# A change to a kernel

A Trainium2 kernel in Tile for eight cores. Each change is traced through the code before it is run; then its result is given, and at the end why.

## The inputs

From the reference program:

~~~python
D_MODEL = 1024
BATCH = 1
SEQ = 1024
DEPTH = 1
D_MIX = D_MODEL
D_HGRN = D_MIX // 2
HGRN_HEAD_DIM = 128
HGRN_HEADS = D_HGRN // HGRN_HEAD_DIM
HGRN_CHUNK = 64
D_RG = D_MIX - D_HGRN
RG_BLOCKS = 8
RG_BLOCK_DIM = D_RG // RG_BLOCKS
CONV_WIDTH = 4
RG_C = 8.0
D_IN = 4 * D_HGRN + 2 * D_RG
N_GROUPS = 4
EXPERTS_PER_GROUP = 8
N_EXPERTS = N_GROUPS * EXPERTS_PER_GROUP
TOP_K = 2
D_EXPERT = D_MODEL // 2
MOE_BLOCK = 256
EPS = 1e-6
kernel_name = "hybrid_hgrn2_rglru_hmoe_block"
_drawn_inputs = setup_float32
def setup_float32(seed: int = 0) -> dict:
    key = jax.random.key(0)
    ks = jax.random.split(key, 28)
    f32 = jnp.float32
    def nrm(k, shape, fan_in):
        return jax.random.normal(k, shape, f32) * (fan_in ** -0.5)
    def gain(k, n):
        return 1.0 + 0.05 * jax.random.normal(k, (DEPTH, n), f32)
    def small(k, shape):
        return 0.01 * jax.random.normal(k, shape, f32)
    u = jax.random.uniform(ks[17], (DEPTH, D_RG), f32, minval=0.9, maxval=0.999)
    s = u ** (1.0 / RG_C)
    rg_lambda = jnp.log(s) - jnp.log1p(-s)
    return {
        "x": jax.random.normal(ks[0], (BATCH, SEQ, D_MODEL), f32),
        "c": jax.random.normal(ks[1], (BATCH, D_MODEL), f32),
        "w_ada": 0.5 * nrm(ks[2], (DEPTH, D_MODEL, 6 * D_MODEL), D_MODEL),
        "b_ada": small(ks[3], (DEPTH, 6 * D_MODEL)),
        "g_pre_mix": gain(ks[4], D_MODEL),
        "g_post_mix": gain(ks[5], D_MODEL),
        "g_pre_ffn": gain(ks[6], D_MODEL),
        "g_post_ffn": gain(ks[7], D_MODEL),
        "w_in": nrm(ks[8], (DEPTH, D_MODEL, D_IN), D_MODEL),
        "hgrn_gamma": jax.random.normal(ks[9], (DEPTH + 1, D_HGRN), f32),
        "hgrn_norm_g": gain(ks[10], D_HGRN),
        "conv_w": nrm(ks[11], (DEPTH, CONV_WIDTH, D_RG), CONV_WIDTH),
        "conv_b": small(ks[12], (DEPTH, D_RG)),
        "rg_w_r": nrm(ks[13], (DEPTH, RG_BLOCKS, RG_BLOCK_DIM, RG_BLOCK_DIM), RG_BLOCK_DIM),
        "rg_b_r": small(ks[14], (DEPTH, D_RG)),
        "rg_w_i": nrm(ks[15], (DEPTH, RG_BLOCKS, RG_BLOCK_DIM, RG_BLOCK_DIM), RG_BLOCK_DIM),
        "rg_b_i": small(ks[16], (DEPTH, D_RG)),
        "rg_lambda": rg_lambda,
        "rg_norm_g": gain(ks[18], D_RG),
        "w_out": nrm(ks[19], (DEPTH, D_MIX, D_MODEL), D_MIX),
        "w_router_group": nrm(ks[20], (DEPTH, D_MODEL, N_GROUPS), D_MODEL),
        "b_router_group": small(ks[21], (DEPTH, N_GROUPS)),
        "w_router_expert": nrm(ks[22], (DEPTH, D_MODEL, N_EXPERTS), D_MODEL),
        "b_router_expert": small(ks[23], (DEPTH, N_EXPERTS)),
        "w1": nrm(ks[24], (DEPTH, N_EXPERTS, D_MODEL, D_EXPERT), D_MODEL),
        "w3": nrm(ks[25], (DEPTH, N_EXPERTS, D_MODEL, D_EXPERT), D_MODEL),
        "w2": nrm(ks[26], (DEPTH, N_EXPERTS, D_EXPERT, D_MODEL), D_EXPERT),
    }
def setup_float32(seed=0):
    import zlib
    import numpy as np
    out = dict(_drawn_inputs(seed))
    spreads = {}
    factors = {'g_post_ffn': 4.133, 'rg_b_r': 8.0, 'rg_b_i': 8.0, 'b_router_group': 6.279}
    for name, (base, spread) in spreads.items():
        noise = np.random.default_rng([zlib.crc32(name.encode()), seed]).standard_normal(out[name].shape)
        drawn = base * np.exp(spread * noise) if base else spread * noise
        out[name] = __import__('jax').numpy.asarray(drawn.astype(out[name].dtype))
    for name, factor in factors.items():
        out[name] = (out[name] * factor).astype(out[name].dtype)
    return out
def setup_inputs():
    return {k: jnp.asarray(v).astype(jnp.bfloat16) for k, v in setup_float32(0).items()}
~~~

## The kernel

This version passes the check below. Parts that the changes do not touch are left out, as marked.

~~~python
import ml_dtypes
import numpy as np
import concourse.bass as bass
import concourse.tile as tile
from concourse import mybir
from concourse.replica_groups import get_cc_xor_peer_info
DT = mybir.dt
F32, F16, BF16 = DT.float32, DT.float16, DT.bfloat16
I32, U32, U16 = DT.int32, DT.uint32, DT.uint16
A = mybir.AluOpType
AF = mybir.ActivationFunctionType
AX = mybir.AxisListType
ET = mybir.EngineType
GROUPS = [list(range(8))]
EPS = 1e-6
NJ = 8
DEPTH = 3
def input_shard_spec():
    c = ("core_a", "core_b", "hbm")
    return {
        "c": (None, c),
        "w_ada": (None, c, None),
        "w1": (None, c, None, None),
        "w3": (None, c, None, None),
        "w2": (None, c, None, None),
    }
# ... lines 27 to 46 left out
def kernel(tc, ins, outs):
    nc = tc.nc
    V, S, P, T = nc.vector, nc.scalar, nc.gpsimd, nc.tensor
# ... lines 50 to 59 left out
    yds = [nc.dram_tensor(f"yd{n}", [1152, 512], BF16) for n in range(2)]
    hrows = nc.dram_tensor("hrows", [1024, 1024], BF16)
    def gather_all(dst, src, pattern):
        with tc.collective(replica_groups=GROUPS, shared_outs=[dst], sems=1) as cc:
            inc = cc.remote_dma_broadcast_einops(dst, src, remote_sem=cc.sems[0], repeat=pattern)
            cc.wait_inc(cc.sems[0], inc, acquire=[dst])
            return cc.triggers[-1]
    chain = []
    def order(inst, prev):
        tc.add_manual_dep(inst.ins, prev.ins.name,
                          mybir.DependencyInfo(mybir.DependencyClass.NoSync, mybir.DependencyReason.DATA), reason="order")
    def after(inst, prev):
        tc.add_manual_dep(inst.ins, prev.ins.name,
                          mybir.DependencyInfo(mybir.DependencyClass.Sync, mybir.DependencyReason.DATA), reason="order")
    def link(ins_):
        d = 1 if len(chain) < 3 else DEPTH
        if len(chain) >= d:
            after(ins_, chain[-d])
        chain.append(ins_)
    def bulk(dst, src, split=2):
        n = dst.shape[1] // split
        for i in range(split):
            link(nc.sync.dma_start(out=dst[:, i * n : (i + 1) * n, :], in_=src[:, i * n : (i + 1) * n, :]))
# ... lines 83 to 85 left out
    with kp_g as kp, wp_g as wp, pp_g as pp:
        def bank(name):
            return pp.tile([128, 512], F32, tag="b1", name=name, bufs=8)
        def w8(name):
            return wp.tile([128, 8, 512], BF16, tag="w8", name=name)
        def warm(n):
            wb = bank("warm")
            for _ in range(n):
                T.matmul(wb[:], zt[:, 0:128], zt[:, 0:512], start=True, stop=True)
        def kview(ap):
            return ap.rearrange("(k p) n -> p k n", p=128)
        def row_view(ap):
            return ap.flatten().rearrange("(k p) -> k p", p=128)
        mx_g = tc.sbuf_pool(name="mx", bufs=1)
        ms_g = tc.manual_schedule(engines={ET.PE, ET.Activation, ET.DVE, ET.Pool, ET.SP})
        with mx_g as cp, ms_g:
            zt = kp.tile([128, 1024], BF16, name="zt")
# ... lines 103 to 105 left out
            vecs = {"a": cp.tile([56, 128], BF16, name="vecA"), "b": cp.tile([36, 128], BF16, name="vecB"),
                    "c": cp.tile([36, 128], BF16, name="vecC")}
            def vload(key, ap, n, eng, t):
                rows[key] = (t, nr[t])
                eng.dma_start(out=vecs[t][nr[t] : nr[t] + n, :], in_=ap)
                nr[t] += n
            x_bf = kp.tile([128, 1024], BF16, name="x_bf")
            xh_bf = cp.tile([3, 1024], BF16, name="xh_bf")
            c_bf = cp.tile([128, 1], BF16, name="c_bf")
            cst = kp.tile([128, 304], F32, name="cst")
            ctab = kp.tile([128, 16], F32, name="ctab")
            wadaA = cp.tile([128, 2048], BF16, name="wadaA", tag="wm")
# ... lines 118 to 128 left out
            def load_win(blk):
                win[blk] = w8(f"win{blk}")
                bulk(win[blk], winv[:, :, blk * 512 : (blk + 1) * 512])
# ... lines 132 to 141 left out
            def yzero(c):
                link(nc.sync.dma_start(out=yds[c % 2][(c // 2) * 512 : (c // 2 + 1) * 512, :].rearrange("(c p) d -> p c d", p=128),
                                       in_=zt[:, 0:512].unsqueeze(1).to_broadcast([128, 4, 512])))
# ... lines 145 to 151 left out
            def f_major(t):
                return t[:].rearrange("p a b -> p (a b)").rearrange("p (f d) -> p f d", f=4)
# ... lines 154 to 170 left out
            ones = kp.tile([128, 128], F32, name="ones")
            P.memset(ones[:], 1.0)
            zeros = cp.tile([128, 128], F32, name="zeros")
            P.memset(zeros[:], 0.0)
            ones16 = kp.tile([128, 128], F16, name="ones16")
            P.memset(ones16[:], 1.0)
            ident = cst[:, 0:128]
            st = kp.tile([128, 16], F32, name="st")
            mhalf = kp.tile([128, 1], F32, name="mhalf")
            P.memset(mhalf[:], -0.5)
            epst = cst[:, 169:170]
            def srnorm(dst, ssq, n):
                S.activation(dst, ssq, AF.Sqrt, scale=1.0 / n, bias=epst)
                V.reciprocal(dst, dst)
            def preload(func, dep):
                S.activation(st[0:1, 15:16], dep, func, scale=0.0)
            def rnorm(dst, ssq, n):
                V.tensor_scalar(dst, ssq, n * EPS, None, A.add)
                P.tensor_tensor(dst, dst, mhalf[0 : dst.shape[0], :], A.pow)
            def col(key, i=0, n=1):
                tt, r = rows[key]
                return cols[tt][:, r + i : r + i + n]
            cols = {}
            def build_cols(t, prev=None):
                n = nr[t]
                vf = cp.tile([n, 128], F32, name=f"vf{t}")
                vi = V.tensor_copy(vf[:], vecs[t][:])
                if prev is not None:
                    order(vi, prev)
                vps = bank(f"vps{t}")
                T.transpose(vps[:, 0:n], vf[:], cst[0:n, 0:n])
                cols[t] = kp.tile([128, n], F32, name=f"cols{t}")
                V.tensor_copy(cols[t][:], vps[:, 0:n])
            def modmm2(w, n, dst):
                ps = bank("mod")
                for b in range(n):
                    T.matmul(ps[:, 2 * b : 2 * b + 2], w[:, b * 128 : (b + 1) * 128], c2[:], start=True, stop=True)
                return lambda: V.tensor_reduce(dst, ps[:, 0 : 2 * n].rearrange("p (b t) -> p b t", t=2), AX.X, A.add)
            def build_cols2(t):
                n = nr[t]
                vf = cp.tile([n, 128], F32, name=f"vf{t}")
                V.tensor_copy(vf[:], vecs[t][:])
                vps = bank(f"vps{t}")
                T.transpose(vps[:, 0:n], vf[:], cst[0:n, 0:n])
                cols[t] = kp.tile([128, n], F32, name=f"cols{t}")
                def fin():
                    V.tensor_copy(cols[t][:], vps[:, 0:n])
                return fin
            cb = cp.tile([128, 448], BF16, name="cb")
            wri = cp.tile([128, 2, 4, 128], BF16, name="wri")
            wr_bf = kp.tile([128, 8, 40], BF16, name="wr_bf")
            br_bf = kp.tile([128, 40], BF16, name="br_bf")
# ... lines 223 to 225 left out
            cth = cp.tile([128, 1], F32, name="cth")
            S.activation(cth[:], c_bf[:], AF.Tanh, scale=0.5)
            cs = cp.tile([128, 1], F32, name="cs")
            V.scalar_tensor_tensor(cs[:], cth[:], 1.0, c_bf[:], A.add, A.mult)
            c2 = cp.tile([128, 2], F16, name="c2")
            V.tensor_scalar(c2[:, 0:1], cs[:], 0.5, None, A.mult)
            V.scalar_tensor_tensor(c2[:, 1:2], cs[:], 0.5, c2[:, 0:1], A.mult, A.subtract)
            def modmm(w, n, dst):
                ps = bank("mod")
                for b in range(n):
                    T.matmul(ps[:, 2 * b : 2 * b + 2], w[:, b * 128 : (b + 1) * 128], c2[:], start=True, stop=True)
                V.tensor_reduce(dst, ps[:, 0 : 2 * n].rearrange("p (b t) -> p b t", t=2), AX.X, A.add)
            warm(8)
            modA_m = cp.tile([128, 16], F32, name="modA_m")
            modmm(wadaA, 16, modA_m[:])
            modA = cp.tile([128, 8, 16], F32, name="modA")
# ... lines 242 to 247 left out
            junk = cp.tile([128, 1024], BF16, name="junk")
# ... lines 249 to 251 left out
            dg = [cp.tile([128, 128], F16, name=f"dgx{i}") for i in range(2)]
            dh = [cp.tile([3, 3], F16, name=f"dhx{i}") for i in range(2)]
            V.tensor_scalar(dg[0][:], ident, st[:, 2:3], None, A.mult)
            V.scalar_tensor_tensor(dg[1][:], ident, st[:, 2:3], dg[0][:], A.mult, A.subtract)
            mA = cp.tile([128, 16], F32, name="mA")
            V.tensor_reduce(mA[:], modA[:].rearrange("p r m -> p m r"), AX.X, A.add)
            B1 = cp.tile([128, 8], F32, name="B1")
            A1 = cp.tile([128, 8], F32, name="A1")
# ... lines 260 to 282 left out
            tri16 = kp.tile([128, 128], F16, name="tri16")
            id16 = kp.tile([128, 128], F16, name="id16")
            idb = kp.tile([128, 128], BF16, name="idb")
# ... lines 286 to 290 left out
            hT = [cp.tile([128, 8, 131], F16, name=f"hT{i}") for i in range(2)]
            hh = cp.tile([128, 8, 3], F32, name="hh")
            xrp = [bank(f"xrp{m}") for m in range(4)]
            for k2 in range(4):
                hf = cp.tile([128, 2, 128], F32, name="hf", tag="hf", bufs=4)
# ... lines 296 to 314 left out
            lbp = cp.tile([128, 5, 4], F32, name="lbp")
            lb, fa, fb, ka, kb = [lbp[:, i, :] for i in range(5)]
            gd = cp.tile([128, 4], F32, name="gd")
            la = cp.tile([128, 8, 4], F32, name="la")
# ... lines 319 to 326 left out
            def proj_T(ps, blk, ms=range(4), n=128):
                for i_, m in enumerate(ms):
                    for k in range(8):
                        for i in range(2):
                            T.matmul(ps[:, i_ * n : (i_ + 1) * n], win[blk][:, k, m * 128 : (m + 1) * 128], hT[i][:, k, 0:n],
                                     start=(k == 0 and i == 0), stop=(k == 7 and i == 1))
            def t512(name, dt=F32, **kw):
                return cp.tile([128, 4, 128], dt, name=name, **kw)
            def v3(ps):
                return ps[:].rearrange("p (m t) -> p m t", m=4)
# ... lines 337 to 341 left out
            cc_ = cp.tile([128, 4, 4], F32, name="cc_")
# ... lines 343 to 356 left out
            xr = [cp.tile([128, 131], F32, name=f"xr{m}") for m in range(4)]
# ... lines 358 to 361 left out
            taps = [cp.tile([128, 2, 128], F32, name=f"tap{j}", tag="hf", bufs=4) for j in range(3)]
# ... lines 363 to 398 left out
            def fprod(l):
                F2 = Fs[l].rearrange("p (b s) -> p b s", s=2)
                Fn = cp.tile([128, 256 >> l], F32, name=f"F{l + 1}")
                V.tensor_mul(Fn[:].unsqueeze(2), F2[:, :, 0:1], F2[:, :, 1:2])
                Fs.append(Fn[:])
            def lv(t, h):
                return t[:].rearrange("p m t -> p (m t)").rearrange("p (b s h) -> p b s h", s=2, h=h)
            QP = t512("QP")
            qk = [t512(f"qk{l}", F16) for l in range(7)]
            def level(l, X, a, E_, lo, hi):
                h = 1 << l
                nb = 512 // (2 * h)
                hs = slice(nb * lo // 4, nb * hi // 4)
                F2 = Fs[l].rearrange("p (b s) -> p b s", s=2)
                E_.tensor_copy(lv(qk[l], h)[:, hs, a, :], lv(X, h)[:, hs, a, :])
                return E_.tensor_mul(lv(X, h)[:, hs, a, :], lv(X, h)[:, hs, a, :],
                              F2[:, hs, 1 - a : 2 - a].to_broadcast([128, nb * (hi - lo) // 4, h]))
# ... lines 416 to 423 left out
            gsum = cp.tile([128, 4], F32, name="gsum")
            def gate_act(j):
                for m in range(4):
                    kw = {} if j else {"accum_out": gsum[:, m : m + 1]}
                    S.activation(gates[j][:, m, :], gps_[j][:, m * 128 : (m + 1) * 128], AF.Tanh, bias=(brh, bih)[j][:, m : m + 1],
                                 scale=0.5, **kw)
# ... lines 430 to 438 left out
            payf = cp.tile([128, 12], F32, name="payf")
            ga = cp.tile([128, 4], F32, name="ga")
# ... lines 441 to 469 left out
            v16 = cp.tile([128, 512], F16, name="v16")
# ... lines 471 to 473 left out
            mBp = cp.tile([128, 32], F32, name="mBp")
# ... lines 475 to 485 left out
            NP = 512 + 24
            pay = cp.tile([128, NP], F16, name="pay")
# ... lines 488 to 496 left out
            modB = cp.tile([128, 8, 32], F32, name="modB")
# ... lines 498 to 502 left out
            allp = cp.tile([128, 8, NP], F16, name="allp")
# ... lines 504 to 513 left out
            def qlevel(l):
                level(l, QP, 1, P, 0, 1)
                return level(l, QP, 1, V, 1, 4)
# ... lines 517 to 520 left out
            allf = cp.tile([128, 8, 12], F32, name="allf")
            allf_i = V.tensor_add(allf[:], allp[:, :, 512:524], allp[:, :, 524:536])
            wD = cp.tile([128, 8, 8], F32, name="wD")
            pt = [cp.tile([128, 16, 8], F32, name=f"pt{i}") for i in range(2)]
            mk = ctab[:, 0:8].unsqueeze(2).to_broadcast([128, 8, 8])
            mki = cp.tile([128, 8, 8], F32, name="mki")
# ... lines 527 to 536 left out
            v32 = cp.tile([128, 512], F32, name="v32")
# ... lines 538 to 545 left out
            xbT = [cp.tile([128, 2, 128], F32, name="xbT", tag="hf", bufs=4) for _ in range(4)]
# ... lines 547 to 554 left out
            sd = cp.tile([128, 4, 32], F32, name="sd")
            mk6 = cb[:, 0:192].rearrange("p (l t) -> p l t", l=6)
            spm = cp.tile([128, 4, 6, 32], F32, name="spm", tag="wm")
# ... lines 558 to 577 left out
            uw = cp.tile([128, 7, 512], F16, name="uw", tag="oTx")
            def uw_c(c, E_):
                E_.tensor_mul(uw[:, c, :].rearrange("p (h v) -> p h v", h=4), allp[:, c, 0:512].rearrange("p (h v) -> p h v", h=4),
                              wD[:, c, 0:4].unsqueeze(2).to_broadcast([128, 4, 128]))
# ... lines 582 to 593 left out
            hin = cp.tile([128, 8, 4], F32, name="hin")
            V.tensor_mul(hin[:], wD[:, :, 4:8], allf[:, :, 8:12])
            hin4 = cp.tile([128, 4], F32, name="hin4")
# ... lines 597 to 604 left out
            mB = kp.tile([128, 32], F32, name="mB")
            A2 = kp.tile([128, 8], F32, name="A2")
            B2 = mB[:, 8:16]
            wrs = kp.tile([128, 8, 40], F32, name="wrs")
            wrb = cp.tile([128, 8, 40], F32, name="wrb")
            gt1 = cp.tile([128, 1024], F32, name="gt1")
            gt2 = kp.tile([128, 1024], F32, name="gt2")
            mt = cp.tile([128, 4, 32], F32, name="mt")
# ... lines 613 to 618 left out
            gv = cp.tile([128, 4, 8], F32, name="gv")
            gvh = cp.tile([128, 2, 8], F16, name="gvh")
# ... lines 621 to 625 left out
            def gdiag(g):
                for i in range(2):
                    t_ = cp.tile([128, 8, 128], F16, name="gd16", bufs=2)
                    src_ = gvh[:, g, :] if i == 0 else gv[:, 2 + g, :]
                    P.tensor_mul(t_[:], ident.unsqueeze(1).to_broadcast([128, 8, 128]), src_.unsqueeze(2).to_broadcast([128, 8, 128]))
                    gd16[g, i] = t_
            P.tensor_mul(wrs[:], wr_bf[:], A2[:].unsqueeze(2).to_broadcast([128, 8, 40]))
            P.tensor_mul(wrb[:], wr_bf[:], B2.unsqueeze(2).to_broadcast([128, 8, 40]))
            wrb1 = cp.tile([128, 40], F32, name="wrb1")
# ... lines 635 to 637 left out
            def row_mm(g):
                gps = [bank("gps"), bank("gps")]
                for n in range(2):
                    for i in range(2):
                        T.matmul(gps[n][:], ones16[:], gd16[g, i][:, n * 4 : n * 4 + 4, :], start=(i == 0), stop=(i == 1))
                return gps
            def row_cp(gps, dst):
                for n in range(2):
                    S.copy(dst[:, n * 512 : (n + 1) * 512], gps[n][:])
# ... lines 647 to 658 left out
            oT2 = [cp.tile([128, 8, 128], F16, name=f"oT2{i}") for i in range(2)]
            rs = cp.tile([128, 8], F32, name="rs")
            eps4k = cp.tile([128, 1], F32, name="eps4k")
            V.memset(eps4k[:], 4096.0 * EPS)
            eps4 = cp.tile([128, 1], F32, name="eps4")
# ... lines 664 to 677 left out
            def rmm(ps, src, ks):
                for k in ks:
                    T.matmul(ps[:, 0:40], src(k), wrs[:, k, :], start=(k == 0), stop=(k == 7))
            brf = cp.tile([128, 40], F32, name="brf")
            x1 = kp.tile([128, 1024], F32, name="x1")
            m1 = cp.tile([128, 1024], F32, name="m1", tag="wm")
            mixa = cp.tile([128, 1024], F32, name="mixa")
            def mix_group(ks, n):
                mix = bank("mix")
                for i in range(2):
                    for k in ks:
                        T.matmul(mix[:], oT2[i][:, k, :], wo[n][:, k, :], start=(k == ks[0] and i == 0), stop=(k == ks[-1] and i == 1))
                return mix
            oT = cp.tile([128, 4, 128], F32, name="oT", tag="oTx")
            nps = bank("nps")
            mixr0 = bank("mix")
            def mixr0_half(i):
                for k in range(4, 8):
                    T.matmul(mixr0[:], oT2[i][:, k, :], wo[0][:, k, :], start=(k == 4 and i == 0), stop=(k == 7 and i == 1))
# ... lines 697 to 729 left out
            def m1T(n):
                tps = bank("tps")
                for k in range(4):
                    T.transpose(tps[:, k * 128 : (k + 1) * 128], m1[:, n * 512 + k * 128 : n * 512 + (k + 1) * 128], ident)
                return tps
            def m1c(n, tps):
                S.copy(x1T[n], tps[:].rearrange("p (k t) -> p k t", k=4))
            x1Tb = cp.tile([128, 8, 128], F32, name="x1Tb", tag="oTx")
# ... lines 738 to 755 left out
            lg = cp.tile([128, 40], F32, name="lg")
            V.tensor_add(brf[:], nps2[:, 64:104], br_bf[:])
            lgx = cp.tile([128, 40], F32, name="lgx")
# ... lines 759 to 761 left out
            x1b = [kp.tile([128, 512], BF16, name=f"x1b{n}") for n in range(2)]
# ... lines 763 to 769 left out
            gm = cp.tile([128, 8], F32, name="gm")
            V.max(gm[:], lg[:, 0:8])
            rt = cp.tile([128, 16], F32, name="rt")
            eg = cp.tile([128, 4], F32, name="eg")
            V.tensor_scalar(rt[:, 0:1], gm[:, 0:1], -1.0, None, A.mult)
            S.activation(eg[:], lg[:, 0:4], AF.Exp, bias=rt[:, 0:1], accum_out=rt[:, 1:2])
            goh = cp.tile([128, 4], F32, name="goh")
            V.tensor_scalar(goh[:], lg[:, 0:4], gm[:, 0:1], None, A.is_ge)
            ml = cp.tile([128, 4, 8], F32, name="ml")
            pen = cp.tile([128, 4], F32, name="pen")
# ... lines 780 to 783 left out
            em = cp.tile([128, 8], F32, name="em")
# ... lines 785 to 792 left out
            wf = kp.tile([128, 32], F32, name="wf")
            wf2 = cp.tile([128, 32], F32, name="wf2")
# ... lines 795 to 797 left out
        with tc.sbuf_pool(name="moe", bufs=1, reuse_waits="tile") as mp:
            wts = mp.tile([128, 8, 4], F32, name="wts")
            w3t, w2t = [mp.tile([128, 8, 512], BF16, name=nm) for nm in ("w3_3", "w2_3")]
# ... lines 801 to 803 left out
            oall = mp.tile([128, 8, 1024], BF16, name="oall")
# ... lines 805 to 814 left out
            m16 = mp.tile([128, 32], F16, name="m16")
# ... lines 816 to 819 left out
            for j in range(1, 8):
                T.matmul(pps[:, 4 * j : 32], ones16[:], m16[:, 0 : 32 - 4 * j], start=False, stop=(j == 7))
            cps = bank("cps")
            for j in range(8):
                T.matmul(cps[:, 0:4], ones16[:], m16[:, 4 * j : 4 * j + 4], start=(j == 0), stop=(j == 7))
            pm = mp.tile([128, 32], F32, name="pm")
            V.tensor_scalar(pm[:], m16[:], -4096.0, 4096.0, A.mult, A.add)
            pi = mp.tile([128, 32], I32, name="pi")
            V.tensor_add(pi[:], pm[:], pps[:, 0:32])
            ri = mp.tile([128, 32], I32, name="ri")
            V.tensor_scalar(ri[:], pi[:], 15, None, A.bitwise_and)
            ji = mp.tile([128, 32], I32, name="ji")
            V.tensor_scalar(ji[:], pi[:], 4, None, A.arith_shift_right)
            def index(jb, nj, sfx):
                ns = 16 * nj
                R = mp.tile([128, 32, 16], F16, name="R" + sfx)
                J = mp.tile([128, 32, nj], F16, name="J" + sfx)
                JT = mp.tile([128, 32, 2, nj], F16, name="JT" + sfx)
                twm = mp.tile([ns, 8, nj], F32, name="twm" + sfx)
                i16 = mp.tile([16, 8 * nj], F32, name="i16" + sfx)
                sl = mp.tile([ns, 4, 2], F32, name="sl" + sfx)
                sun = mp.tile([ns, 4], F32, name="sun" + sfx)
                sidx = mp.tile([ns, 4], U32, name="sidx" + sfx)
                gidx = mp.tile([ns, 4], U32, name="gidx" + sfx)
                V.tensor_tensor(J[:], ji[:].unsqueeze(2).to_broadcast([128, 32, nj]),
                                jb.unsqueeze(1).to_broadcast([128, 32, nj]), A.is_equal)
                V.tensor_tensor(R[:], ri[:].unsqueeze(2).to_broadcast([128, 32, 16]),
                                cst[:, 137:153].unsqueeze(1).to_broadcast([128, 32, 16]), A.is_equal)
                P.tensor_mul(JT[:, :, 0, :].rearrange("p (s e) j -> p s e j", s=8), J[:].rearrange("p (s e) j -> p s e j", s=8),
                             cst[:, 161:169].unsqueeze(2).unsqueeze(3).to_broadcast([128, 8, 4, nj]))
                V.tensor_mul(JT[:, :, 1, :], J[:], wts[:].rearrange("p s e -> p (s e)").unsqueeze(2).to_broadcast([128, 32, nj]))
                ips = bank("ips")
                for e in range(4):
                    for s in range(8):
                        T.matmul(ips[0:16, e * 2 * nj : (e + 1) * 2 * nj], R[:, s * 4 + e, :], JT[:, s * 4 + e, :, :],
                                 start=(s == 0), stop=(s == 7))
                V.tensor_copy(i16[:], ips[0:16, 0 : 8 * nj])
                T.matmul(ips[0:ns, 64 : 64 + 8 * nj], cst[0:16, 170 : 170 + ns], i16[:], start=True, stop=True)
                V.tensor_mul(twm[:], ips[0:ns, 64 : 64 + 8 * nj].rearrange("p (et j) -> p et j", j=nj),
                             cst[0:ns, 128 : 128 + nj].unsqueeze(1).to_broadcast([ns, 8, nj]))
                V.tensor_reduce(sl[:].rearrange("p e t -> p (e t)"), twm[:], AX.X, A.add)
                V.tensor_scalar(gidx[:], sl[:, :, 0], 1.0, 0.0, A.subtract, A.max)
                V.tensor_scalar(sun[:], sl[:, :, 0], 0.0, cst[0:ns, 136:137], A.is_equal, A.mult)
                V.scalar_tensor_tensor(sidx[:], sl[:, :, 0], 1.0, sun[:], A.subtract, A.add)
                return sl, sidx, gidx
            cmi = mp.tile([128, 1], I32, name="cmi")
            jb = mp.tile([128, 4], F32, name="jb")
            V.tensor_scalar(jb[:], cst[:, 153:157], 8.0, None, A.add)
            cmx = mp.tile([128, 1], F32, name="cmx")
            V.tensor_reduce(cmx[:], cps[:, 0:4], AX.X, A.max)
            V.tensor_scalar(cmi[:], cmx[:], 65.0, 0.0, A.subtract, A.max)
            V.tensor_scalar(cmi[:], cmi[:], 6, None, A.arith_shift_right)
            sl, sidx, gidx = index(cst[:, 153:161], 8, "")
            xgs = []
            for e in range(4):
                xg = mp.tile([128, 1024], BF16, name="xg", bufs=4)
                x_i = P.indirect_dma_start(xg[:], None, hrows[:, :], bass.IndirectOffsetOnAxis(ap=gidx[:, e : e + 1], axis=0))
                if e == 2:
                    for q_ in late_gated:
                        after(q_, x_i)
                xgs.append(xg)
            def overflow():
                nb = nc.values_load(cmi[0:1, 0:1], min_val=0, max_val=15)
                with tc.If(nb > 0):
                    with tc.For_i(0, nb, 1):
                        slo, sidxo, gidxo = index(jb[:], 4, "o")
                        V.tensor_scalar(jb[:], jb[:], 4.0, None, A.add)
                        xgo, xTo = [], []
                        for e in range(4):
                            xg = mp.tile([64, 1024], BF16, name="xgo", bufs=4)
                            P.indirect_dma_start(xg[:], None, hrows[:, :], bass.IndirectOffsetOnAxis(ap=gidxo[:, e : e + 1], axis=0))
                            xgo.append(xg)
                        for e in range(4):
                            w1t, w3t, w2v = ew[e]
                            xp = bank("xp")
                            for k in range(8):
                                T.matmul(xp[:, k * 64 : (k + 1) * 64], xgo[e][:, k * 128 : (k + 1) * 128], idb[0:64, 0:64], start=True, stop=True)
                            xT = mp.tile([128, 8, 64], BF16, name="xTo", bufs=2)
                            for k in range(8):
                                V.tensor_scalar(xT[:, k, :], xp[:, k * 64 : (k + 1) * 64], A2[:, k : k + 1], B2[:, k : k + 1], A.mult, A.add)
                            hp = []
                            for wt in (w1t, w3t):
                                p_ = bank("fp")
                                for f in range(4):
                                    for k in range(8):
                                        T.matmul(p_[:, f * 64 : (f + 1) * 64], wt[:, k, f * 128 : (f + 1) * 128], xT[:, k, :],
                                                 start=(k == 0), stop=(k == 7))
                                hp.append(p_)
                            sg = mp.tile([128, 256], F32, name="sgo", bufs=2)
                            S.activation(sg[:], hp[0][:, 0:256], AF.Silu)
                            act = mp.tile([128, 4, 64], BF16, name="acto", bufs=2)
                            V.tensor_mul(act[:], sg[:].rearrange("p (f t) -> p f t", f=4), hp[1][:, 0:256].rearrange("p (f t) -> p f t", f=4))
                            for n in range(2):
                                py = bank("fy")
                                for f in range(4):
                                    T.matmul(py[0:64, :], act[:, f, :], w2v[:, f, n * 512 : (n + 1) * 512], start=(f == 0), stop=(f == 3))
                                yrow = mp.tile([64, 512], BF16, name="yrowo", bufs=4)
                                S.activation(yrow[:], py[0:64, :], AF.Copy, scale=slo[:, e, 1:2])
                                P.indirect_dma_start(yds[n][:, :], bass.IndirectOffsetOnAxis(ap=sidxo[:, e : e + 1], axis=0), yrow[:], None,
                                                     compute_op=A.add)
            warm(10)
            overflow()
            def block():
                xTs, acts = {}, {}
                xps_ = {}
                def xp_mm(e):
                    for n in range(2):
                        xp = bank("xp")
                        xps_[e, n] = xp
                        for k in range(4):
                            T.matmul(xp[:, k * 128 : (k + 1) * 128], xgs[e][:, n * 512 + k * 128 : n * 512 + (k + 1) * 128], idb[:],
                                     start=True, stop=True)
                def xp_cp(e):
                    xT = mp.tile([128, 8, 128], BF16, name="xT", bufs=4)
                    xTs[e] = xT
                    for kk in range(8):
                        src_ = xps_[e, kk // 4][:, (kk % 4) * 128 : (kk % 4 + 1) * 128]
                        if kk < 4:
                            S.activation(xT[:, kk, :], src_, AF.Identity, bias=B2[:, kk : kk + 1], scale=A2[:, kk : kk + 1])
                        else:
                            V.tensor_scalar(xT[:, kk, :], src_, A2[:, kk : kk + 1], B2[:, kk : kk + 1], A.mult, A.add)
                def stage_h(e, nxt=None):
                    w1t, w3t, w2v = ew[e]
                    p1, p3 = bank("p1"), [bank("p3a"), bank("p3b")]
                    sg = mp.tile([128, 512], F32, name="sg", bufs=2)
                    for pts, wt in (([p1[:, 0:256], p1[:, 256:512]], w1t), (p3, w3t)):
                        if pts is p3:
                            S.activation(sg[:], p1[:], AF.Silu)
                            if nxt is not None:
                                xp_mm(nxt)
                                xp_cp(nxt)
                        for f in range(4):
                            for k in range(8):
                                T.matmul(pts[f // 2][:, (f % 2) * 128 : (f % 2 + 1) * 128], wt[:, k, f * 128 : (f + 1) * 128], xTs[e][:, k, :],
                                         start=(k == 0), stop=(k == 7))
                    acts[e] = mp.tile([128, 4, 128], BF16, name="act", bufs=4)
                    for j in range(2):
                        js = slice(j * 256, (j + 1) * 256)
                        V.tensor_mul(acts[e][:, 2 * j : 2 * j + 2, :], sg[:, js].rearrange("p (f t) -> p f t", f=2),
                                     p3[j][:, 0:256].rearrange("p (f t) -> p f t", f=2))
                def stage_y(e, n):
                    w2v = ew[e][2]
                    yrow = mp.tile([128, 512], BF16, name="yrow", bufs=4)
                    py = bank("py")
                    for f in range(4):
                        T.matmul(py[:], acts[e][:, f, :], w2v[:, f, n * 512 : (n + 1) * 512], start=(f == 0), stop=(f == 3))
                    if n:
                        V.tensor_scalar(yrow[:], py[:], sl[:, e, 1:2], None, A.mult)
                    else:
                        S.activation(yrow[:], py[:], AF.Copy, scale=sl[:, e, 1:2])
                    P.indirect_dma_start(yds[n][:, :], bass.IndirectOffsetOnAxis(ap=sidx[:, e : e + 1], axis=0), yrow[:], None,
                                         compute_op=A.add)
# ... lines 972 to 987 left out
                preload(AF.Sqrt, sl[0:1, 0, 0:1])
                stage_y(3, 1)
            with tc.manual_schedule(engines={ET.PE, ET.Activation, ET.DVE}):
                block()
            warm(24)
            ysl = mp.tile([128, 8, 1024], BF16, name="ysl")
            cuts = [slice(0, 512), slice(512, 832), slice(832, 1024)]
            with tc.collective(replica_groups=GROUPS, shared_outs=[ysl[:]], sems=3) as cc:
                incs = []
                for n, ns in enumerate(cuts):
                    h0 = 512 * (n > 0)
                    incs.append(cc.remote_dma_broadcast_einops(ysl[:, :, ns], yds[n > 0][0:1024, ns.start - h0 : ns.stop - h0],
                                                               remote_sem=cc.sems[n],
                                                               rearrange="R (S p) d -> S p R d"))
                for n, ns in enumerate(cuts):
                    cc.wait_inc(cc.sems[n], incs[n], acquire=[ysl[:, :, ns]])
            junk2 = mp.tile([128, 1024], BF16, name="junk2")
            y = mp.tile([128, 1024], F32, name="y")
            ss = mp.tile([128, 4], F32, name="ss")
# ... lines 1007 to 1015 left out
            ob = mp.tile([128, 1024], BF16, name="ob")
# ... lines 1017 to 1039 left out
~~~

## The check

Each version is built for the chip and then run in the instruction-level simulator with its race detector on. The run must end, and the outputs must be finite and agree with the reference within bounds. A version can fail by a data race, a semaphore race, a deadlock, NaN or inf, wrong values, a read of memory that it has not written, or a refusal by the build. The simulator fills memory that was never written with NaN and refuses most reads of bytes that still belong to an earlier tile. Tile gives a tile its slot at its first write; tiles of one tag take their slots in the order in which the code first writes them, while other ready work may be reordered; a deadlock over slots is found when the kernel is built.

## Change 1, to the kernel above

~~~diff
--- before.py
+++ after.py
@@ -830,9 +830,10 @@
             V.tensor_scalar(ri[:], pi[:], 15, None, A.bitwise_and)
             ji = mp.tile([128, 32], I32, name="ji")
             V.tensor_scalar(ji[:], pi[:], 4, None, A.arith_shift_right)
-            def index(jb, nj, sfx):
+            R = mp.tile([128, 32, 16], F16, name="R")
+            cmi = mp.tile([128, 1], I32, name="cmi")
+            def index(jb, nj, sfx, E_):
                 ns = 16 * nj
-                R = mp.tile([128, 32, 16], F16, name="R" + sfx)
                 J = mp.tile([128, 32, nj], F16, name="J" + sfx)
                 JT = mp.tile([128, 32, 2, nj], F16, name="JT" + sfx)
                 twm = mp.tile([ns, 8, nj], F32, name="twm" + sfx)
@@ -843,9 +844,7 @@
                 gidx = mp.tile([ns, 4], U32, name="gidx" + sfx)
                 V.tensor_tensor(J[:], ji[:].unsqueeze(2).to_broadcast([128, 32, nj]),
                                 jb.unsqueeze(1).to_broadcast([128, 32, nj]), A.is_equal)
-                V.tensor_tensor(R[:], ri[:].unsqueeze(2).to_broadcast([128, 32, 16]),
-                                cst[:, 137:153].unsqueeze(1).to_broadcast([128, 32, 16]), A.is_equal)
-                P.tensor_mul(JT[:, :, 0, :].rearrange("p (s e) j -> p s e j", s=8), J[:].rearrange("p (s e) j -> p s e j", s=8),
+                E_.tensor_mul(JT[:, :, 0, :].rearrange("p (s e) j -> p s e j", s=8), J[:].rearrange("p (s e) j -> p s e j", s=8),
                              cst[:, 161:169].unsqueeze(2).unsqueeze(3).to_broadcast([128, 8, 4, nj]))
                 V.tensor_mul(JT[:, :, 1, :], J[:], wts[:].rearrange("p s e -> p (s e)").unsqueeze(2).to_broadcast([128, 32, nj]))
                 ips = bank("ips")
@@ -862,63 +861,90 @@
                 V.tensor_scalar(sun[:], sl[:, :, 0], 0.0, cst[0:ns, 136:137], A.is_equal, A.mult)
                 V.scalar_tensor_tensor(sidx[:], sl[:, :, 0], 1.0, sun[:], A.subtract, A.add)
                 return sl, sidx, gidx
-            cmi = mp.tile([128, 1], I32, name="cmi")
             jb = mp.tile([128, 4], F32, name="jb")
             V.tensor_scalar(jb[:], cst[:, 153:157], 8.0, None, A.add)
-            cmx = mp.tile([128, 1], F32, name="cmx")
-            V.tensor_reduce(cmx[:], cps[:, 0:4], AX.X, A.max)
-            V.tensor_scalar(cmi[:], cmx[:], 65.0, 0.0, A.subtract, A.max)
-            V.tensor_scalar(cmi[:], cmi[:], 6, None, A.arith_shift_right)
-            sl, sidx, gidx = index(cst[:, 153:161], 8, "")
-            xgs = []
-            for e in range(4):
-                xg = mp.tile([128, 1024], BF16, name="xg", bufs=4)
-                x_i = P.indirect_dma_start(xg[:], None, hrows[:, :], bass.IndirectOffsetOnAxis(ap=gidx[:, e : e + 1], axis=0))
-                if e == 2:
-                    for q_ in late_gated:
-                        after(q_, x_i)
-                xgs.append(xg)
-            def overflow():
-                nb = nc.values_load(cmi[0:1, 0:1], min_val=0, max_val=15)
+            def fetch(sfx):
+                slo, sidxo, gidxo = index(jb[:], 4, sfx, V)
+                xgo = []
+                for e in range(4):
+                    xg = mp.tile([64, 1024], BF16, name="xg" + sfx, bufs=4 if sfx == "o" else 2)
+                    P.indirect_dma_start(xg[:], None, hrows[:, :], bass.IndirectOffsetOnAxis(ap=gidxo[:, e : e + 1], axis=0))
+                    xgo.append(xg)
+                return slo, sidxo, xgo
+            def extra(slo, sidxo, xgo):
+                def prep_mm(e):
+                    xps = [bank("xp"), bank("xp")]
+                    for kk in range(8):
+                        T.matmul(xps[kk // 4][:, (kk % 4) * 64 : (kk % 4 + 1) * 64], xgo[e][:, kk * 128 : (kk + 1) * 128],
+                                 idb[0:64, 0:64], start=True, stop=True)
+                    return xps
+                def prep_cp(xps):
+                    xT = mp.tile([128, 8, 64], BF16, name="xTo", bufs=2)
+                    for k in range(4):
+                        S.activation(xT[:, k, :], xps[0][:, k * 64 : (k + 1) * 64], AF.Identity, bias=B2[:, k : k + 1],
+                                     scale=A2[:, k : k + 1])
+                        V.tensor_scalar(xT[:, 4 + k, :], xps[1][:, k * 64 : (k + 1) * 64], A2[:, 4 + k : 5 + k],
+                                        B2[:, 4 + k : 5 + k], A.mult, A.add)
+                    return xT
+                acto = {}
+                def y_out(e):
+                    for n in range(2):
+                        py = bank("fy")
+                        for f in range(4):
+                            T.matmul(py[0:64, :], acto[e][:, f, :], ew[e][2][:, f, n * 512 : (n + 1) * 512], start=(f == 0), stop=(f == 3))
+                        yrow = mp.tile([64, 512], BF16, name="yrowo", bufs=3)
+                        if n:
+                            V.tensor_scalar(yrow[:], py[0:64, :], slo[:, e, 1:2], None, A.mult)
+                        else:
+                            S.activation(yrow[:], py[0:64, :], AF.Copy, scale=slo[:, e, 1:2])
+                        P.indirect_dma_start(yds[n][:, :], bass.IndirectOffsetOnAxis(ap=sidxo[:, e : e + 1], axis=0), yrow[:], None,
+                                             compute_op=A.add)
+                with tc.manual_schedule(engines={ET.PE, ET.Activation, ET.DVE}):
+                    xTn = prep_cp(prep_mm(0))
+                    for e in range(4):
+                        xT = xTn
+                        hp = [bank("fp"), bank("fp")]
+                        sg = mp.tile([128, 256], F32, name="sgo", bufs=2)
+                        for p_, wt in zip(hp, ew[e][0:2]):
+                            if p_ is hp[1]:
+                                S.activation(sg[:], hp[0][:, 0:256], AF.Silu)
+                                if e < 3:
+                                    xTn = prep_cp(prep_mm(e + 1))
+                            for f in range(4):
+                                for k in range(8):
+                                    T.matmul(p_[:, f * 64 : (f + 1) * 64], wt[:, k, f * 128 : (f + 1) * 128], xT[:, k, :],
+                                             start=(k == 0), stop=(k == 7))
+                        acto[e] = mp.tile([128, 4, 64], BF16, name="acto", bufs=2)
+                        V.tensor_mul(acto[e][:], sg[:].rearrange("p (f t) -> p f t", f=4),
+                                     hp[1][:, 0:256].rearrange("p (f t) -> p f t", f=4))
+                        if e:
+                            y_out(e - 1)
+                    y_out(3)
+            def overflow(first, nb):
                 with tc.If(nb > 0):
-                    with tc.For_i(0, nb, 1):
-                        slo, sidxo, gidxo = index(jb[:], 4, "o")
+                    extra(*first)
+                    with tc.For_i(1, nb, 1):
                         V.tensor_scalar(jb[:], jb[:], 4.0, None, A.add)
-                        xgo, xTo = [], []
-                        for e in range(4):
-                            xg = mp.tile([64, 1024], BF16, name="xgo", bufs=4)
-                            P.indirect_dma_start(xg[:], None, hrows[:, :], bass.IndirectOffsetOnAxis(ap=gidxo[:, e : e + 1], axis=0))
-                            xgo.append(xg)
-                        for e in range(4):
-                            w1t, w3t, w2v = ew[e]
-                            xp = bank("xp")
-                            for k in range(8):
-                                T.matmul(xp[:, k * 64 : (k + 1) * 64], xgo[e][:, k * 128 : (k + 1) * 128], idb[0:64, 0:64], start=True, stop=True)
-                            xT = mp.tile([128, 8, 64], BF16, name="xTo", bufs=2)
-                            for k in range(8):
-                                V.tensor_scalar(xT[:, k, :], xp[:, k * 64 : (k + 1) * 64], A2[:, k : k + 1], B2[:, k : k + 1], A.mult, A.add)
-                            hp = []
-                            for wt in (w1t, w3t):
-                                p_ = bank("fp")
-                                for f in range(4):
-                                    for k in range(8):
-                                        T.matmul(p_[:, f * 64 : (f + 1) * 64], wt[:, k, f * 128 : (f + 1) * 128], xT[:, k, :],
-                                                 start=(k == 0), stop=(k == 7))
-                                hp.append(p_)
-                            sg = mp.tile([128, 256], F32, name="sgo", bufs=2)
-                            S.activation(sg[:], hp[0][:, 0:256], AF.Silu)
-                            act = mp.tile([128, 4, 64], BF16, name="acto", bufs=2)
-                            V.tensor_mul(act[:], sg[:].rearrange("p (f t) -> p f t", f=4), hp[1][:, 0:256].rearrange("p (f t) -> p f t", f=4))
-                            for n in range(2):
-                                py = bank("fy")
-                                for f in range(4):
-                                    T.matmul(py[0:64, :], act[:, f, :], w2v[:, f, n * 512 : (n + 1) * 512], start=(f == 0), stop=(f == 3))
-                                yrow = mp.tile([64, 512], BF16, name="yrowo", bufs=4)
-                                S.activation(yrow[:], py[0:64, :], AF.Copy, scale=slo[:, e, 1:2])
-                                P.indirect_dma_start(yds[n][:, :], bass.IndirectOffsetOnAxis(ap=sidxo[:, e : e + 1], axis=0), yrow[:], None,
-                                                     compute_op=A.add)
-            warm(10)
-            overflow()
+                        extra(*fetch("q"))
+            with tc.manual_schedule(engines={ET.PE, ET.Activation, ET.DVE, ET.Pool}):
+                V.tensor_tensor(R[:], ri[:].unsqueeze(2).to_broadcast([128, 32, 16]),
+                                cst[:, 137:153].unsqueeze(1).to_broadcast([128, 32, 16]), A.is_equal)
+                sl, sidx, gidx = index(cst[:, 153:161], 8, "", P)
+                cmx = mp.tile([128, 1], F32, name="cmx")
+                V.tensor_reduce(cmx[:], cps[:, 0:4], AX.X, A.max)
+                V.tensor_scalar(cmi[:], cmx[:], 65.0, 0.0, A.subtract, A.max)
+                V.tensor_scalar(cmi[:], cmi[:], 6, None, A.arith_shift_right)
+                xgs = []
+                for e in range(4):
+                    xg = mp.tile([128, 1024], BF16, name="xg", bufs=4)
+                    x_i = P.indirect_dma_start(xg[:], None, hrows[:, :], bass.IndirectOffsetOnAxis(ap=gidx[:, e : e + 1], axis=0))
+                    if e == 2:
+                        for q_ in late_gated:
+                            after(q_, x_i)
+                    xgs.append(xg)
+                warm(4)
+                first = fetch("o")
+            nb = nc.values_load(cmi[0:1, 0:1], min_val=0, max_val=15)
             def block():
                 xTs, acts = {}, {}
                 xps_ = {}
@@ -930,7 +956,7 @@
                             T.matmul(xp[:, k * 128 : (k + 1) * 128], xgs[e][:, n * 512 + k * 128 : n * 512 + (k + 1) * 128], idb[:],
                                      start=True, stop=True)
                 def xp_cp(e):
-                    xT = mp.tile([128, 8, 128], BF16, name="xT", bufs=4)
+                    xT = mp.tile([128, 8, 128], BF16, name="xT", bufs=2)
                     xTs[e] = xT
                     for kk in range(8):
                         src_ = xps_[e, kk // 4][:, (kk % 4) * 128 : (kk % 4 + 1) * 128]
@@ -952,7 +978,7 @@
                             for k in range(8):
                                 T.matmul(pts[f // 2][:, (f % 2) * 128 : (f % 2 + 1) * 128], wt[:, k, f * 128 : (f + 1) * 128], xTs[e][:, k, :],
                                          start=(k == 0), stop=(k == 7))
-                    acts[e] = mp.tile([128, 4, 128], BF16, name="act", bufs=4)
+                    acts[e] = mp.tile([128, 4, 128], BF16, name="act", bufs=3)
                     for j in range(2):
                         js = slice(j * 256, (j + 1) * 256)
                         V.tensor_mul(acts[e][:, 2 * j : 2 * j + 2, :], sg[:, js].rearrange("p (f t) -> p f t", f=2),
@@ -985,10 +1011,11 @@
                 stage_y(2, 1)
                 stage_h(3)
                 stage_y(3, 0)
-                preload(AF.Sqrt, sl[0:1, 0, 0:1])
                 stage_y(3, 1)
             with tc.manual_schedule(engines={ET.PE, ET.Activation, ET.DVE}):
                 block()
+            overflow(first, nb)
+            preload(AF.Sqrt, sl[0:1, 0, 0:1])
             warm(24)
             ysl = mp.tile([128, 8, 1024], BF16, name="ysl")
             cuts = [slice(0, 512), slice(512, 832), slice(832, 1024)]
~~~

### Trace

1. The diff in order.
 - `R` becomes one `mp` tile and `cmi` moves up; `index` gains `E_` and no longer builds `R`.
 - The JT multiply runs on `E_`.
 - `fetch(sfx)` holds the overflow index and gathers. The tag is `xgo` (4 slots) or `xgq` (2 slots).
 - `extra` is the expert pass in a manual schedule: `xp` split over two banks, `xTo` 2, `sgo` 2, `acto` 2, `yrowo` 4 to 3.
 - `overflow(first, nb)` runs one `extra`, then `For_i(1, nb, 1)`.
 - The first index, the `cmi` arithmetic, the `xgs` gathers, `warm(4)` and `fetch("o")` enter a manual schedule that includes Pool. `nb` is loaded before `block`.
 - In `block`, `xT` goes 4 to 2 and `act` 4 to 3.
 - `overflow` moves behind `block`; `preload` moves behind `overflow`.

2. Is `R` written before each read, and is one copy right? `R[:]` compares `ri[:]` with `cst[:, 137:153]`; neither depends on `jb` or `nj`. Its write is the first V instruction of the new manual block. The matmuls reading `R[:, s * 4 + e, :]` are traced later, in all three uses. The old `Ro` held the same values, so sharing loses nothing.

3. Trip arithmetic. `cmi = max(cmx - 65, 0) >> 6`. Count 128 gives 63 >> 6 = 0. Count 129 gives 64 >> 6 = 1; 192 gives 1; 193 gives 2; 1024 gives 959 >> 6 = 14, below 15. The first index covers 8 x 16 = 128 slots, and each extra pass 4 x 16 = 64.
 `jb` starts at `cst[:, 153:157]` + 8. The old loop indexed and then added 4, so passes saw offsets 8, 12, 16. Now `fetch("o")` reads 8 before any increment, and loop trip i = 1 adds 4 first and reads 12, trip 2 reads 16. For `nb = 1` the loop has zero trips; for `nb = 14` it has 13 and the last offset is 8 + 52 = 60, as before. The pass with offset 8 is fetched even at `nb = 0`, where it is unused.

4. What does the early fetch read when no expert overflows? Empty slots give `sl = 0`, `gidx = max(0 - 1, 0) = 0`, a legal row of `hrows`. No scatter follows outside `If(nb > 0)`. The speculative gather is in bounds.

5. First manual block, engine orders.
 - DVE: R, J, JT half 1, `i16`, `twm` through `sidx`, cmx, cmi, then the same index chain for "o" with its JT half 0 on V.
 - Pool: JT half 0, four `xg` gathers, four `xgo` gathers.
 - PE: `ips` matmuls, the spread matmul, `warm(4)`, the second `ips`.
 Is there a cycle? Pool's JT needs J, DVE's `i16` needs PE, PE needs both JT halves; every edge points forward in the list. `late_gated` waits on gather e = 2, whose inputs are `gidx` and `hrows`; nothing printed on that path reads the gated loads. Banks in use are `pps`, `cps`, `ips`, `warm`, `ips`, within the eight of tag `b1`; `cps` is released by the cmx reduce.

6. The new V multiply has SBUF inputs `J` and `cst[:, 161:169]`, both starting at partition 0, so the quadrant hazard does not arise. The pattern is the one Pool ran, with nj = 4.

7. `extra`, by hand. e = 0: PE writes two `xp` banks, S and V copy them to xTo slot 0; `hp[0]` is written; `prep_mm(1)` takes two banks and the copies fill xTo slot 1; `hp[1]` follows; V writes acto slot 0. e = 1: `hp[0]`, then `prep_mm(2)` fills xTo slot 0, whose last reader is `hp[1]` of e = 0, earlier on PE. V writes acto slot 1, then `y_out(0)`. e = 2: xTo slot 1 was freed by e = 1; acto slot 0 was freed by `y_out(0)`. e = 3: no preparation, acto slot 1 freed by `y_out(1)`; then `y_out(2)`, and `y_out(3)`. At most six banks arise before the first two are released, so eight suffice.
 Within a bank S and V do not meet: S reads `xps[0]`, V reads `xps[1]`; S reads `hp[0]`, V reads `hp[1]`; `fy` goes to one engine each. The Trainium skill's PSUM page says same bank and quadrant on two engines at once collides; these are separate tiles in separate banks.

8. `yrowo` with 3 slots: the fourth row waits for the first scatter. That scatter depends on its row and on earlier accesses to `yds[0]`, none of which needs the fourth row.

9. Does `xgq` with 2 slots lock? Gather 2 waits until the transpose matmuls of `xgq` 0 finish in `prep_mm(0)`, which needs only gather 0. Gather 3 waits for `prep_mm(1)`, in e = 0, needing only gather 1. Even if Pool keeps gathers ahead of scatters, the first `yrowo` shortage comes at `y_out(1)`, after `prep_mm(3)`. So gather 3 never waits on a scatter. The chain drains.

10. `block` with `xT` 2: `stage_h(e, nxt)` writes `xTs[nxt]` before the w3 matmuls of e. With nxt = e + 1 the live pair is e and e + 1, and e - 1 finished earlier on PE. With nxt = e + 2 the copies would have to wait for the w3 matmuls of e. The call order is partly left out; the printed tail `stage_h(3)` with no nxt fits the first form. `act` 3 needs act 0's `stage_y` matmuls finished before the fourth `act` is written; the tail has `stage_y(2, 1)` before `stage_h(3)`, so two older experts would most naturally be done by then.

11. Order on `yds`. Block scatters and overflow scatters both accumulate into `yds[n][:, :]`. The DMA page of the Trainium skill warns that an accumulate beside another access of the same bytes loses updates unless it waits. All these instructions name the whole tensor as destination, so Tile's access history orders them, and the broadcast reads of `yds` come after. Swapping the sums changes only bf16 rounding order.

12. Do the tiles used late survive? `ew` weights, `A2`, `B2`, `idb`, `sl`: no printed line after `block` reallocates their tags, and `ysl` is a new tile. `slo`, `sidxo` and `xgo` from `first` have tags that the loop does not use, since it uses suffix "q". `preload` writes only `st[0:1, 15:16]` from the live `sl`.

13. Space. Added: `xgq` 2 x 2048 = 4096 and about 1.1 KiB of small "q" tiles. Removed: `Ro` 1024, one `yrowo` 1024, two `xT` 4096, one `act` 1024, total 7168. Before padding the pool shrinks by about 2 KiB.

14. Weighing. The riskiest new access is the two-slot `xgq` gather behind matmuls traced later; `prep_mm(e + 1)` sitting before `hp[1]` closes it. The halved `xT` is next, resting on the unseen call order. Manual schedules inside `If` and a loop that may have zero trips are builder questions with no printed line against them. No fault follows from the visible code, so a pass is forecast, with slot deadlock as the leading alternative.

Verdict before the run: it passes the check (chance of passing: 75 in 100).

### Result

The version passed the check.

## Why change 1 passed

A near version deadlocked:

~~~text
concourse.bass_interp.DeadlockException: Deadlock detected!
Tile slo_2170 (needed by I-2152, BassTileLoopBlock from kernel.py::942) is waiting for a slot of tag 'slo' (without tag= or offset=, a tile's tag is its name) of pool 'moe' (bufs=1); all of that tag's slots are held by slo_1623.
If the tiles on a line above must be live at the same time, raise bufs= for their tag or give some of them another tag.
Core 0 deadlocked waiting for tile slot slo_2170 (space=SB, bytes=4096, tag=Some("slo_moe_1481")) in instruction I-2152
~~~

From that version to this one (the hunks that bear on the fault; 6 others are left out):

~~~diff
--- before.py
+++ after.py
@@ -863,25 +862,11 @@
                 V.scalar_tensor_tensor(sidx[:], sl[:, :, 0], 1.0, sun[:], A.subtract, A.add)
                 return sl, sidx, gidx
-            cmi = mp.tile([128, 1], I32, name="cmi")
             jb = mp.tile([128, 4], F32, name="jb")
             V.tensor_scalar(jb[:], cst[:, 153:157], 8.0, None, A.add)
-            cmx = mp.tile([128, 1], F32, name="cmx")
-            V.tensor_reduce(cmx[:], cps[:, 0:4], AX.X, A.max)
-            V.tensor_scalar(cmi[:], cmx[:], 65.0, 0.0, A.subtract, A.max)
-            V.tensor_scalar(cmi[:], cmi[:], 6, None, A.arith_shift_right)
-            sl, sidx, gidx = index(cst[:, 153:161], 8, "", P)
-            xgs = []
-            for e in range(4):
-                xg = mp.tile([128, 1024], BF16, name="xg", bufs=4)
-                x_i = P.indirect_dma_start(xg[:], None, hrows[:, :], bass.IndirectOffsetOnAxis(ap=gidx[:, e : e + 1], axis=0))
-                if e == 2:
-                    for q_ in late_gated:
-                        after(q_, x_i)
-                xgs.append(xg)
-            def fetch():
-                slo, sidxo, gidxo = index(jb[:], 4, "o", V)
+            def fetch(sfx):
+                slo, sidxo, gidxo = index(jb[:], 4, sfx, V)
                 xgo = []
                 for e in range(4):
-                    xg = mp.tile([64, 1024], BF16, name="xgo", bufs=4)
+                    xg = mp.tile([64, 1024], BF16, name="xg" + sfx, bufs=4 if sfx == "o" else 2)
                     P.indirect_dma_start(xg[:], None, hrows[:, :], bass.IndirectOffsetOnAxis(ap=gidxo[:, e : e + 1], axis=0))
                     xgo.append(xg)
@@ -936,14 +921,29 @@
                             y_out(e - 1)
                     y_out(3)
-            def overflow(first):
-                nb = nc.values_load(cmi[0:1, 0:1], min_val=0, max_val=15)
+            def overflow(first, nb):
                 with tc.If(nb > 0):
                     extra(*first)
                     with tc.For_i(1, nb, 1):
                         V.tensor_scalar(jb[:], jb[:], 4.0, None, A.add)
-                        extra(*fetch())
-            first = fetch()
-            warm(10)
-            overflow(first)
+                        extra(*fetch("q"))
+            with tc.manual_schedule(engines={ET.PE, ET.Activation, ET.DVE, ET.Pool}):
+                V.tensor_tensor(R[:], ri[:].unsqueeze(2).to_broadcast([128, 32, 16]),
+                                cst[:, 137:153].unsqueeze(1).to_broadcast([128, 32, 16]), A.is_equal)
+                sl, sidx, gidx = index(cst[:, 153:161], 8, "", P)
+                cmx = mp.tile([128, 1], F32, name="cmx")
+                V.tensor_reduce(cmx[:], cps[:, 0:4], AX.X, A.max)
+                V.tensor_scalar(cmi[:], cmx[:], 65.0, 0.0, A.subtract, A.max)
+                V.tensor_scalar(cmi[:], cmi[:], 6, None, A.arith_shift_right)
+                xgs = []
+                for e in range(4):
+                    xg = mp.tile([128, 1024], BF16, name="xg", bufs=4)
+                    x_i = P.indirect_dma_start(xg[:], None, hrows[:, :], bass.IndirectOffsetOnAxis(ap=gidx[:, e : e + 1], axis=0))
+                    if e == 2:
+                        for q_ in late_gated:
+                            after(q_, x_i)
+                    xgs.append(xg)
+                warm(4)
+                first = fetch("o")
+            nb = nc.values_load(cmi[0:1, 0:1], min_val=0, max_val=15)
             def block():
                 xTs, acts = {}, {}
~~~

The fragile place is the overflow fetch, called twice: once before `tc.If(nb > 0)` and again inside `tc.For_i(1, nb, 1)`. The first set of tiles is still needed by `extra(*first)` inside the `If`.

The near version ran `index(jb[:], 4, "o", V)` in both calls. Both wanted tag `slo`, which has one slot. The message says so: `slo_2170`, needed by `I-2152`, a `BassTileLoopBlock`, waits while `slo_1623` holds all of that tag's slots. In code order the last read of the first `slo` comes before the loop. It was first written outside the `If`, which schedules as one unit, so its release likely falls behind the whole `If`, and the loop inside can never start. That placement is inferred; the decisive rule, one held slot for two needed tiles, comes from the message.

This version passes `sfx`: `fetch("o")` outside and `extra(*fetch("q"))` in the loop. `slq`, `sidxq` and `xgq` then have slots of their own. `sidxo` and `xgo` crossed the `If` in the same way; the message names only `slo`. In the kernel before the change, the only `index(..., "o")` call stood inside the loop, so no outer tile held its tags.

The two `xgq` slots suffice, because the transposes of experts 0 and 1 need only gathers 0 and 1.

On a chip. No chip run of this version is shown, and a pass in the simulator leaves that open.

The trace in hindsight. The forecast was right. Step 12 decided it: tiles of `first` "have tags that the loop does not use, since it uses suffix "q"". It treated this as survival of data and did not see that a shared tag would lock the loop; step 14 ranked the two-slot `xgq` gather first instead. Step 9's argument for `xgq` holds on recount.



Step 10 rested on left-out lines for the call order of `stage_h`. The pass settles that `xT` with 2 slots and `act` with 3 drain, and that the manual schedules inside `If` and the loop build.

To carry over. When a helper that builds tiles is called once before a conditional and again in a loop inside it, check every tile of the first call that is read inside the conditional: if the loop's call uses the same tag, there must be a slot for both at once.
